# A change to a kernel

A Trainium2 kernel in raw Bass. Each change is traced through the code before it is run; then its result is given, and at the end why.

## The inputs

From the reference program:

~~~python
D_MODEL = 1024
BATCH = 1
SEQ = 128
DEPTH = 4
DEC_BATCH = 1
DEC_SEQ = 128
PAST_LEN = 128
GRID_W = 64
MIXER_KINDS = ('attn', 'mlstm', 'gla')
N_MIXERS = 3
EPS = 1e-6
ATT_HEADS = 16
ATT_KV_HEADS = 4
ATT_GROUP = ATT_HEADS // ATT_KV_HEADS
HEAD_DIM = D_MODEL // ATT_HEADS
WINDOW = 128
Q_BLOCK = 128
ROPE_BASE = 10000.0
MLSTM_HEADS = 8
MLSTM_DK = D_MODEL // MLSTM_HEADS
MLSTM_DV = 2 * D_MODEL // MLSTM_HEADS
MLSTM_CHUNK = 64
CONV_W = 3
GLA_HEADS = 4
GLA_DK = D_MODEL // 2 // GLA_HEADS
GLA_DV = D_MODEL // GLA_HEADS
GLA_GATE_RANK = 16
GLA_TAU = 16.0
GLA_CHUNK = 16
N_EXPERTS = 16
N_GROUPS = 4
EXPERTS_PER_GROUP = N_EXPERTS // N_GROUPS
TOP_K = 2
D_EXPERT = D_MODEL // 2
kernel_name = 'hybrid_dit_attn_mlstm_gla_moe_step'
~~~

The reference program's inputs, by name, type and shape:

~~~text
x_prompt: float32 [1, 128, 1024]
x_sample: float32 [1, 128, 1024]
cache_k_0: float32 [1, 128, 4, 64]
cache_v_0: float32 [1, 128, 4, 64]
state_mlstm_C_1: float32 [1, 2, 8, 256, 128]
state_mlstm_n_1: float32 [1, 2, 8, 128]
state_mlstm_m_1: float32 [1, 2, 8]
state_gla_S_2: float32 [1, 2, 4, 128, 256]
cache_k_3: float32 [1, 128, 4, 64]
cache_v_3: float32 [1, 128, 4, 64]
c: float32 [1, 1024]
c_ctx: float32 [1024]
w_mod: float32 [4, 1024, 6144]
b_mod: float32 [4, 6144]
norm1_g: float32 [4, 1024]
norm2_g: float32 [4, 1024]
final_g: float32 [1024]
router_w: float32 [1024, 16]
router_b: float32 [16]
moe_wg: float32 [4, 16, 1024, 512]
moe_wu: float32 [4, 16, 1024, 512]
moe_wd: float32 [4, 16, 512, 1024]
attn0_w_qkv: float32 [1024, 1536]
attn0_sink: float32 [16]
attn0_w_o: float32 [1024, 1024]
mlstm1_w_in: float32 [1024, 6176]
mlstm1_b_gates: float32 [32]
mlstm1_conv: float32 [3, 2048]
mlstm1_norm_g: float32 [2048]
mlstm1_w_out: float32 [2048, 1024]
gla2_w_in: float32 [1024, 3072]
gla2_w_a1: float32 [2, 1024, 16]
gla2_w_a2: float32 [2, 16, 512]
gla2_b_a: float32 [2, 512]
gla2_norm_g: float32 [1024]
gla2_w_out: float32 [1024, 1024]
attn3_w_qkv: float32 [1024, 1536]
attn3_sink: float32 [16]
attn3_w_o: float32 [1024, 1024]
~~~

## The kernel

This version passes the check below. Parts that the changes do not touch are left out, as marked.

~~~python
from contextlib import ExitStack
import numpy as np
import concourse.bass as bass
from concourse import mybir
F32 = mybir.dt.float32
I32 = mybir.dt.int32
ALU = mybir.AluOpType
ACT = mybir.ActivationFunctionType
AX = mybir.AxisListType
P = 128
D = 1024
T = 128
N2 = 2 * T
KD = D // P
DEPTH = 4
EPS = 1e-6
HEADS, KV, HD = 16, 4, 64
MH, MDK, MDV = 8, 128, 256
GH, GDK, GDV = 4, 128, 256
# ... lines 20 to 25 stand in the diff
NB = T // GB
CONST = {}
def constants():
    cols, at = [], 0
    def add(name, a):
        nonlocal at
        full = np.zeros((P, a.shape[1]), np.float32)
        full[:a.shape[0]] = a
        CONST[name] = (at, at + a.shape[1])
        cols.append(full)
        at += a.shape[1]
    i = np.arange(P)
    add("ident", np.eye(P))
    add("ones", np.ones((P, P)))
# ... lines 40 to 42 left out
    pos = np.where(f[:, None] < half, (i // 64)[None, :], (i % 64)[None, :]).astype(np.float32)
    ang = pos * inv.astype(np.float32)[f % nf][:, None]
# ... lines 45 to 72 left out
    add("code_e", np.broadcast_to(np.tile(np.arange(16.0), 3), (P, 48)))
# ... lines 74 to 78 left out
PR = {"n1": 0, "n2": 32, "fin": 64, "cc": 72, "cl": 80, "mg": 88, "gg": 104, "ba": 112,
      "bm": 128, "conv": 320, "n0": 368}
NPR = 384
def plan_chunks():
    chunks = []
    mod = lambda l, lo, hi: [("mod", l, c) for c in range(lo, hi)]
    chunks += mod(0, 0, 4)
    chunks += [("qkv", 0, 2)] + mod(0, 4, 8) + [("qkv", 0, 0)] + mod(0, 8, 12) + [("qkv", 0, 1)] + mod(1, 0, 8)
    chunks += [("wo", 0, 0), ("wo", 0, 1)]
    for l in range(DEPTH):
        if l == 1:
            for c in range(12):
                chunks += [("min", 1, c)] + (mod(2, c, c + 1) if c < 8 else [])
            chunks += [("c0", 1, 0)] + [("mout", 1, (c, r)) for c in range(2) for r in range(2)]
        if l == 2:
            for c in range(6):
                chunks += [("gin", 2, c)] + (mod(3, 2 * c, 2 * c + 2) if c < 4 else [])
            chunks += [("s0", 2, 0)] + [("gout", 2, c) for c in range(2)]
        if l == 3:
# ... lines 98 to 104 stand in the diff
def mod_count(l, c):
    return 14 * l + c + 1 + (c > 3) + (c > 9)
WARM = (8, 2, 8, 4, 8, 1)
UNITS = [(0, c) for c in range(4, 12)] + [(1, c) for c in range(4)]
# ... lines 109 to 115 left out
STEP = {name: (sem, i + 1) for sem, names in STEPS.items() for i, name in enumerate(names)}
def program(nc, I, O):
    with ExitStack() as ctx:
        def sb(name, shape, dt=F32):
            return ctx.enter_context(nc.sbuf_tensor(name, shape, dt))
        sems = {}
        def S(name):
            name = STEP[name][0] if name in STEP else name
            if name not in sems:
                sems[name] = ctx.enter_context(nc.semaphore(name))
            return sems[name]
        PS = ctx.enter_context(nc.psum_tensor("PS", [P, 8, 512], F32))
        ring = sb("ring", [P, RING, 8, 512])
        CN = sb("consts", [P, NCONST])
        PRM = sb("prm", [P, NPR])
        X = sb("X", [P, KD, N2])
        H = sb("H", [P, KD, N2])
        SQ = sb("SQ", [P, KD, N2])
        RS = sb("RS", [P, 2, N2])
        MC = sb("MC", [P, 2, 96])
        CS = sb("CS", [P, KD, 32])
        RW = sb("RW", [P, KD, NE])
        RB = sb("RB", [P, NE])
        SK = sb("SK", [P, 2, HEADS])
# ... lines 140 to 146 stand in the diff
        def shaped(v, shape):
            if len(shape) == 2:
                return v.rearrange("p (a b) -> p a b", a=shape[0])
            if len(shape) == 3:
# ... lines 151 to 154 left out
        def ar(at, *shape):
            n = int(np.prod(shape))
            assert at + n <= ARN, (at, shape)
            return shaped(arena[:, at:at + n], shape)
        def sq(at, *shape):
            return shaped(SQ[:, :, :].rearrange("p a b -> p (a b)")[:, at:at + int(np.prod(shape))], shape)
        def sm(at, *shape):
            return shaped(small[:, at:at + int(np.prod(shape))], shape)
        def c_(name):
            a, b = CONST[name]
            return CN[:, a:b]
        def prm(name, n, off=0):
            return PRM[:, PR[name] + off:PR[name] + off + n]
        def bank(b, lo=0, hi=512):
            return PS[:, b, lo:hi]
        def mod_col(l, v, k, s):
            j = (v * 8 + k) * 2 + s
            return MC[:, l % 2, j:j + 1]
        def last(ap, n):
            return ap.unsqueeze(len(ap.shape)).broadcast_to(list(ap.shape) + [n])
        def mid(ap, n):
# ... lines 176 to 195 stand in the diff
        KDUP = ar(2560, KV, 3, T)
        KC = ar(4096, 512)
        VL = ar(4608, 256)
        CV = ar(4864, 256)
# ... lines 200 to 213 left out
        mRAW = sq(0, 4, N2)
        mROW = sq(1024, 4, N2)
        mSC, mEM = sm(0, N2), sm(256, N2)
        mAC = sm(512, 2, 40)
        mQS = H[:, :, :].rearrange("p a b -> p (a b)").rearrange("p (d h t) -> p d h t", d=2, h=MH)
# ... lines 219 to 240 left out
        def serial(eng):
            count = {}
            def run(ins, sem):
                sem = STEP[sem][0] if sem in STEP else sem
                ins.then_inc(S(sem), 1)
                count[sem] = count.get(sem, 0) + 1
                eng.wait_ge(S(sem), count[sem])
            return run
        def wait(eng, sem, v):
            if not isinstance(v, int) or v > 0:
                eng.wait_ge(S(sem), v)
        def after(eng, name):
            eng.wait_ge(S(name), STEP[name][1])
        def landed(pe, n, i=0):
            pe.wait_ge(S(f"landed{n % RING}"), 16 * (n // RING + 1) + 16 * i)
            return slot_view(CHUNKS[n][0], n % RING)
        def slot_view(kind, slot):
            v = ring[:, slot].rearrange("p a b -> p (a b)")
            if kind in ("wd", ):
                return v.rearrange("p (k n) -> p k n", k=4)
            if kind == "c0":
                return v.rearrange("p (k n) -> p k n", k=32)
            if kind == "s0":
                return v[:, 0:2048].rearrange("p (k n) -> p k n", k=8)
            return ring[:, slot]
        def used(n):
            kind, l, c = CHUNKS[n]
            a = l // 3
            return {"mod": lambda: ("mod_rows", 12 * l + c + 1),
                    "qkv": lambda: ("a_kv", 2 * a + 2) if c == 2 else ("a_q", 8 * a + 4 * c + 4),
                    "wo": lambda: ("a_y", 8 * a + 4 * c + 4),
                    "min": lambda: [("l_qk", 4 * c + 4), ("l_v", 2 * c - 6), ("l_o", 4 * c - 28)][c // 4],
                    "c0": lambda: ("l_h", MH),
                    "mout": lambda: ("l_y", 4 * c[0] + 4) if c[1] else ("l_y0", c[0] + 1),
# ... lines 275 to 283 stand in the diff
            if kind == "mod":
                return cols(I["w_mod"][l], c)
            if kind == "qkv":
                return cols(I[f"attn{l}_w_qkv"], c)
            if kind == "wo":
                return cols(I[f"attn{l}_w_o"], c)
            if kind == "min":
                return cols(I["mlstm1_w_in"], c)
            if kind == "mout":
                return cols(I["mlstm1_w_out"], c[0], c[1])
            if kind == "gin":
                return cols(I["gla2_w_in"], c)
            if kind == "gout":
                return cols(I["gla2_w_out"], c)
            if kind == "c0":
                return I["state_mlstm_C_1"][0].rearrange("d h (j p) k -> p (d h j) k", p=P)
            if kind == "s0":
                return I["state_gla_S_2"][0].rearrange("d h k v -> k (d h) v")
            return expert_weights(kind, l, c)
        def expert_weights(kind, l, e):
            return I["moe_" + kind][l, bass.ds(e, 1)].rearrange("o (p k) n -> p (o k) n", p=P)
# ... lines 305 to 310 left out
        def _(sp):
            def load(n):
                kind, l, c = CHUNKS[n]
                if n == 1:
                    sp.wait_ge(S("load_p"), 16 * 12)
                    sp.wait_ge(S("load_x"), 32)
                if n >= RING:
                    wait(sp, *used(n - RING))
                sp.dma_start(slot_view(kind, n % RING), src_of(kind, l, c)).then_inc(S(f"landed{n % RING}"), 16)
            n = 0
            for l in range(DEPTH):
                while n < POS["wg", l, 0]:
# ... lines 323 to 326 left out
                sp.wait_ge(S("x"), KD * (2 * l + 2))
                sp.wait_ge(S("out"), (32, 80, 112, 144)[l])
                def weight(j, p, par, i):
                    kind = CHUNKS[n + j][0]
                    sem, count = used(n + j)
                    step = 2
                    slot = (n + j) % RING
                    if j < 2:
                        sp.wait_ge(S(f"landed{slot}"), 16 * ((n + j) // RING + par) + 32 * i)
                        dst = EXTRA[j] if par else slot_view(kind, slot)
# ... lines 337 to 343 stand in the diff
                    for par in range(2):
                        for j in range(6):
                            weight(j, 2 * i + par, par, i)
                n += 3 * NE
                sp.wait_ge(S("table"), l + 1)
                nx = sp.value_load(EXI[0:1, 16:17], min_val=0, max_val=8)
                before = sp.value_load(EXI[0:1, 17:18], min_val=1, max_val=64)
                with sp.If(nx > 0):
                    for j in range(3):
                        wait(sp, *used(n - 6 + 2 * j))
                    with sp.Fori(0, nx) as i:
                        e = sp.value_load(EXI[0:1, bass.ds(i, 1)], min_val=0, max_val=NE - 1)
                        sp.wait_ge(S("x_down"), before + i)
                        for j, w in enumerate(("wg", "wu", "wd")):
                            sp.dma_start(slot_view(w, (n - 6 + 2 * j) % RING), expert_weights(w, l, e)).then_inc(S(f"x_landed{j}"), 16)
                sp.wait_ge(S("x_down"), before + nx)
            sp.wait_ge(S("y_sb"), 4)
            sp.dma_start(O["y_prompt"][0], XR[:, 0]).then_inc(S("out"), 16)
            sp.dma_start(O["y_sample"][0], XR[:, 1]).then_inc(S("out"), 16)
            sp.wait_ge(S("out"), 16 * (4 + 3 + 2 + 2))
            for j in range(2):
                sp.wait_ge(S(f"out_C{j}"), 16 * MH)
        @block.gpsimd
        def _(pool):
# ... lines 368 to 371 left out
            for d in range(2):
                for g in range(2):
                    at = 16 * d + 8 * g
                    pool.dma_start(WGT[:, :, g, 32 * d:32 * d + 8], gates[:, :, at:at + 8]).then_inc(S("load_g"), 16)
                    pool.dma_start(BGT[32 * d:32 * d + 8, g:g + 1],
# ... lines 377 to 382 stand in the diff
            for d in range(2):
                for h in range(MH):
                    r = 8 * d + h
                    pool.tensor_copy(mN0[:, r, 32 * d + h:32 * d + h + 1], prm("n0", 1, r)).then_inc(S("n0"), 1)
            pool.wait_ge(S("x"), KD * 4)
            pool.memset(WA1, 0.0).then_inc(S("pad"), 1)
# ... lines 389 to 398 stand in the diff
            A = nc.scalar.activation
            def load(dst, src, sem):
                act.dma_start(dst, src).then_inc(S(sem), 16)
            load(CN[:, :], I["consts"], "load_c")
# ... lines 403 to 417 left out
            for a, l in enumerate((0, 3)):
# ... lines 419 to 557 left out
            def gla():
                after(act, "g_u")
                run(A(gU, PS[0:64, 4, 0:N2], ACT.Copy), "g_u_sb")
                def qk(m):
                    act.wait_ge(S("g_qk"), m + 1)
                    dst = (gQ if m < 4 else gK)[:, 2 * (m % 4):2 * (m % 4) + 2]
# ... lines 564 to 580 left out
                for i in range(2 * NB):
                    d, blk, lo, hi = gla_block(i)
# ... lines 583 to 592 left out
                for h in range(GH):
                    act.wait_ge(S("g_o"), h + 1)
                    v = bank(h).rearrange("p (j n) -> p j n", j=2)
                    run(A(gOG[:, 2 * h:2 * h + 2], v, ACT.Copy), "g_os")
# ... lines 597 to 600 left out
                run(A(mROW[0:8, 1], PS[0:8, 6, 0:N2], ACT.Sqrt, bias=c_("eps")[0:8], scale=1.0 / GDV), "g_root")
                for i in range(4):
                    act.wait_ge(S("g_s"), i + 1)
                    run(A(gSO[:, 2 * i:2 * i + 2], bank(i).rearrange("p (a b) -> p a b", a=2), ACT.Copy), "g_s_sb")
                for d in range(2):
                    load(O["S"][0, d].rearrange("h k v -> k h v"), gSO[:, 4 * d:4 * d + 4], "out")
            def moe(l):
                act.wait_ge(S("logitT"), l + 1)
                run(A(RT[0:NE, 0:N2], PS[0:NE, 5, 0:N2], ACT.Copy), "logitT_sb")
                run(A(RT[0:1, 480:481], eps1, ACT.Sigmoid), "scalar")
                act.wait_ge(S("logit"), l + 1)
                run(A(RT[:, 256:288], bank(4, 0, 32), ACT.Sigmoid), "score")
                for b in range(4):
                    if l + 1 < DEPTH and b < 3:
                        mod(l + 1, 9 + b)
# ... lines 616 to 645 stand in the diff
                with act.If(nx > 0):
                    with act.Fori(0, nx) as i:
                        act.wait_ge(S("x_up"), before + i)
                        evac(SG[0:64], PS[0:64, 4], ACT.Silu, "x_silu", before + i)
                        act.wait_ge(S("x_down"), before + i + 1)
                        evac(YS[0:64, 0:512], PS[0:64, 4], ACT.Copy, "x_part", before + i)
                        evac(YS[0:64, 512:1024], PS[0:64, 5], ACT.Copy, "x_ys", before + i)
            for c in range(4):
                mod(0, c)
            for l in range(DEPTH):
# ... lines 656 to 663 left out
                moe(l)
            norm(2 * DEPTH)
            for k in range(KD):
                act.wait_ge(S("xn"), KD * 2 * DEPTH + k + 1)
                run(A(H[:, k], H[:, k], ACT.Copy, scale=prm("fin", 1, k)), "h0")
# ... lines 669 to 673 left out
        def _(pe):
            mm, tp = pe.matmul, pe.transpose
            def group(out, pairs, sem=None, first=True, final=True, fill=None):
# ... lines 677 to 681 left out
                if sem:
                    ins.then_inc(S(sem), 1)
# ... lines 684 to 689 left out
            pe.nop().then_inc(S("x_down"), 1)
            pe.nop().then_inc(S("x_scatter"), 1)
# ... lines 692 to 702 left out
            def mod_rows(l, c):
                w = landed(pe, POS["mod", l, c])
                if l or c:
                    before = (l, c - 1) if c else (l - 1, 11)
                    pe.wait_ge(S("mod"), mod_count(*before))
# ... lines 708 to 711 left out
            def mod_cols(l, c):
                pe.wait_ge(S("mod_sb"), 12 * l + c + 1)
                rows = MPW if l and c >= 8 else MP[l]
# ... lines 715 to 717 left out
            def sumsq(n):
                pe.wait_ge(S("mod"), mod_count(0, 3) if n == 0 else mod_count((n + 1) // 2, 7) if n % 2 and n < 7 else mod_count(min(n // 2, 3), 11))
                for k in range(KD):
                    pe.wait_ge(S("sq"), KD * n + k + 1)
# ... lines 722 to 815 left out
            def out_proj(sem, base, n0, src, r):
                for c in range(2):
                    w = landed(pe, n0 + c)
                    for m in range(4 * c, 4 * c + 4):
                        if m >= 4:
                            pe.wait_ge(S("x"), KD * (r + 1) + m - 3)
                        group(bank(m % 4, 0, N2), zip(tile(w, m % 4), [src[:, k] for k in range(KD)]), sem)
            def mlstm():
# ... lines 824 to 877 left out
                pe.wait_ge(S("n0"), 16)
# ... lines 879 to 899 left out
                for h in range(MH):
                    wait(pe, "l_c_sb", h - 1)
                    for j in range(2):
                        at = MDV * h + P * j
# ... lines 904 to 911 left out
                tp(PS[0:16, 4, 128:256], mNS, ident).then_inc(S("l_nT"), 1)
# ... lines 913 to 919 left out
                for h in range(MH):
                    wait(pe, "l_hq", h - 3)
                    for j in range(2):
                        at = MDV * h + P * j
# ... lines 924 to 953 left out
            def gla():
# ... lines 955 to 984 left out
                for i in range(2 * NB):
# ... lines 986 to 989 left out
                    d, blk, lo, hi = gla_block(i)
# ... lines 991 to 1011 left out
                for h in range(GH):
                    for j in range(2):
                        at = GDV * h + P * j
# ... lines 1015 to 1044 left out
            def moe(l):
                n0 = POS["wg", l, 0]
# ... lines 1047 to 1049 left out
                for k in range(KD):
                    h_ready(n, k)
                    ins = mm(PS[0:NE, 5, 0:N2], RW[:, k], H[:, k], start=(k == 0), stop=(k == KD - 1))
                ins.then_inc(S("logitT"), 1)
                for s in range(2):
                    for c in range(2):
                        for k in range(4 * c, 4 * c + 4):
                            ins = tp(bank(2 * s + c, P * (k % 4), P * (k % 4) + P), H[:, k, T * s:T * s + T], ident)
                        ins.then_inc(S("ht"), 1)
                pe.wait_ge(S("logitT_sb"), l + 1)
                for s in range(2):
                    ins = tp(bank(4, NE * s, NE * s + NE), RT[0:NE, T * s:T * s + T], ident[0:NE, 0:NE])
# ... lines 1062 to 1065 left out
                        mod_cols(l + 1, c)
                warm(WARM[3] if l + 1 < DEPTH else WARM[4])
                pe.wait_ge(S("routed"), l + 1)
                M = RT[:, 384:416].rearrange("p (s e) -> p s e", s=2)
# ... lines 1070 to 1096 stand in the diff
                        ins = tp(bank(b, P * f, P * f + P), HID[:, P * f:P * f + P], ident)
                    ins.then_inc(S(sem), 1)
                def down(ws, j, b):
                    for f in range(4):
# ... lines 1101 to 1172 stand in the diff
                mod_rows(0, c)
                mod_cols(0, c)
            for l in range(DEPTH):
                sumsq(2 * l)
# ... lines 1177 to 1187 left out
                moe(l)
            sumsq(2 * DEPTH)
            for c in range(2):
                pe.wait_ge(S("h0"), KD * 2 * DEPTH + 4 * c + 4)
                for s in range(2):
                    for k in range(4 * c, 4 * c + 4):
                        ins = tp(bank(2 * s + c, P * (k % 4), P * (k % 4) + P), H[:, k, T * s:T * s + T], ident)
                    ins.then_inc(S("yT"), 1)
        @block.vector
        def _(v):
# ... lines 1198 to 1204 stand in the diff
                v.wait_ge(S("xT"), b + 1)
                for k in (2 * b, 2 * b + 1):
                    run(v.tensor_copy(X[:, k], bank(b, N2 * (k % 2), N2 * (k % 2) + N2)), "x")
            v.wait_ge(S("load_b"), 48)
            def mod(l, c):
# ... lines 1210 to 1212 left out
                if c in (3, 9):
                    vec, g = (1, "n1") if c == 3 else (4, "n2")
                    mv = m[:, 8 * vec:8 * vec + 8]
                    run(stt(mv, mv, 1.0, last(prm(g, 8, 8 * l), 2), ALU.add, ALU.mult), "mod")
            def norm(n, l=None, vec=None):
# ... lines 1218 to 1220 left out
                def xn(k):
                    tt(H[:, k], X[:, k], RS[:, 1], ALU.mult).then_inc(S("xn"), 1)
                xn(0)
                for k in range(KD):
                    if k + 1 < KD:
                        xn(k + 1)
                    if l is not None:
                        v.wait_ge(S("xn"), KD * n + k + 1)
                        ts(H[:, k, T:N2], H[:, k, T:N2], mod_col(l, vec + 1, k, 1), mod_col(l, vec, k, 1), ALU.mult, ALU.add).then_inc(S("h1"), 1)
            def residual(sem, base, l, vec, src):
                for m in range(KD):
                    if sem:
                        v.wait_ge(S(sem), base + m + 1)
                    y = src(m)
                    stt(X[:, m, 0:T], y[:, 0:T], mod_col(l, vec, m, 0), X[:, m, 0:T], ALU.mult, ALU.add)
                    stt(X[:, m, T:N2], y[:, T:N2], mod_col(l, vec, m, 1), X[:, m, T:N2], ALU.mult, ALU.add).then_inc(S("x"), 1)
# ... lines 1237 to 1278 left out
            def mlstm():
# ... lines 1280 to 1290 left out
                def both(dst, src, init, op1, ones_=ones):
                    for d in range(2):
                        for s in range(2):
                            rows = slice(32 * d, 32 * d + 8)
# ... lines 1295 to 1363 left out
            def gla():
# ... lines 1365 to 1385 left out
                def diff(i):
                    d, blk, lo, hi = gla_block(i)
# ... lines 1388 to 1396 left out
                for i in range(2 * NB):
                    if i + 1 < 2 * NB:
                        diff(i + 1)
                    d, blk, lo, hi = gla_block(i)
# ... lines 1401 to 1439 left out
            def moe(l):
                def two(at, n=NE):
                    return RT[:, at:at + 2 * n].rearrange("p (s e) -> p s e", s=2)
                def flat(at, n):
                    return RT[:, at:at + n]
                def go(ins, sem="dve"):
                    run(ins, sem)
                sc, sel, M, cmb, rk = two(256), two(288), two(384), two(416), two(448)
# ... lines 1448 to 1451 left out
                lo = RT[:, 528:544].rearrange("p (g a) -> p g a", a=2)
# ... lines 1453 to 1462 left out
                def best(src, prio, n, out, s0):
                    mx, eq = flat(s0, 2), flat(s0 + 8, 2 * n).rearrange("p (s e) -> p s e", s=2)
# ... lines 1465 to 1467 left out
                    go(v.tensor_reduce(mx, eq, AX.X, ALU.max))
                    go(tt(out, eq, last(mx, n), ALU.is_equal))
                gm = flat(572, 8).rearrange("p (s g) -> p s g", s=2)
                best(t1.rearrange("p (s g) -> p s g", s=2), c_("gprio"), NG, gm, 600)
                big = flat(584, 8)
                go(ts(big, flat(572, 8), 1.0, 1e30, ALU.subtract, ALU.mult))
                sg = RT[:, 288:320].rearrange("p (g e) -> p g e", e=EPG)
                go(tt(sg, sg, last(flat(572, 8), EPG), ALU.mult))
                go(tt(sg, sg, last(big, EPG), ALU.add))
                oh1, oh2 = two(640), two(672)
                best(sel, c_("prio"), NE, oh1, 720)
                if l + 1 < DEPTH:
                    mod(l + 1, 10)
                go(stt(sel, oh1, -2e30, sel, ALU.mult, ALU.add))
                best(sel, c_("prio"), NE, oh2, 720)
                go(tt(M, oh1, oh2, ALU.add), "routed")
                if l + 1 < DEPTH:
                    mod(l + 1, 11)
                go(tt(cmb, M, sc, ALU.mult))
                ws = flat(800, 2)
                go(v.tensor_reduce(ws, cmb, AX.X, ALU.add))
                go(v.reciprocal(ws, ws))
# ... lines 1490 to 1508 stand in the diff
                def by_k(hid):
# ... lines 1510 to 1546 stand in the diff
                    go(v.memset(cum, 0.0), "dve")
                go(ts(fx[:, 17:18], cum, 1.0, None, ALU.add), "dve")
# ... lines 1549 to 1564 stand in the diff
                with v.If(nx > 0):
# ... lines 1566 to 1586 stand in the diff
                v.wait_ge(S("x_scatter"), before + nx)
                residual(None, 0, l, 5, lambda m: bank(m // 2, N2 * (m % 2), N2 * (m % 2) + N2))
            for c in range(4):
                mod(0, c)
            for l in range(DEPTH):
# ... lines 1592 to 1596 left out
                moe(l)
# ... lines 1598 to 1617 left out
~~~

## The check

Each version is built for the chip and then run in the instruction-level simulator with its race detector on. The run must end, and the outputs must be finite and agree with the reference within bounds. A version can fail by a data race, a semaphore race, a deadlock, NaN or inf, wrong values, a read of memory that it has not written, or a refusal by the build. The simulator fills memory that was never written with NaN and refuses most reads of bytes that still belong to an earlier tile.

## Change 1, to the kernel above

~~~diff
--- before.py
+++ after.py
@@ -20,6 +20,7 @@
 NE, NG, EPG = 16, 4, 4
 FE = 512
 SLOTS = 64
+DENSE = 4 * T
 NPAIR = NE // 2
 RING = 6
 GB = 32
@@ -98,7 +99,7 @@
             chunks += [("qkv", 3, c) for c in (2, 0, 1)] + [("wo", 3, c) for c in range(2)]
         if l + 1 < DEPTH:
             chunks += mod(l + 1, 8, 12)
-        chunks += [(w, l, p + NPAIR * e) for p in range(NPAIR) for w in ("wg", "wu", "wd") for e in range(2)]
+        chunks += [(w, l, 2 * p + e) for p in range(NPAIR) for w in ("wg", "wu", "wd") for e in range(2)]
     return chunks
 CHUNKS = plan_chunks()
 POS = {chunk: n for n, chunk in enumerate(CHUNKS)}
@@ -140,7 +141,7 @@
         WGT = sb("WGT", [P, KD, 2, 40])
         BGT = sb("BGT", [40, 2])
         M0 = sb("M0", [40, 2])
-        EXI = sb("EXI", [1, 24], I32)
+        EXI = sb("EXI", [1, 48], I32)
         small = sb("small", [P, 640])
         ARN = 17800
         arena = sb("arena", [P, ARN])
@@ -176,20 +177,24 @@
             return ap.unsqueeze(1).broadcast_to([ap.shape[0], n, ap.shape[1]])
         ident, ones = c_("ident"), c_("ones")
         BANKS = ((4, 5), (6, 7))
+        GBANK = (0, 1, 2, 3, 6, 7, 4, 5)
         XR = ar(0, 2, 1024)
         PT = ar(4096, 3, P)
-        HT = ar(0, 2, 1024)
-        XG = ar(3072, KD, P)
-        SG = ar(4096, FE)
-        HID = ar(4608, FE)
-        HTS = ar(5120, FE // P, P)
-        WTS = ar(2048, 2, 320)
-        YS = ar(6144, 1024)
-        PB = ar(7168, 2, 2, SLOTS)
-        WB = ar(7424, 2, 2, SLOTS)
-        RT = ar(7680, 1920)
+        XD = ar(0, KD, DENSE + SLOTS)
+        SG = ar(4608, FE)
+        HID = ar(5120, FE)
+        HTS = ar(5632, FE // P, P)
+        WTS = ar(6144, 2, N2)
+        WB = ar(6656, 2, 2, SLOTS)
+        RT = ar(6912, 1920)
+        HT = sq(0, 2, 1024)
+        XG = sq(0, 2, KD, P)
+        hflat = H[:, :, :].rearrange("p a b -> p (a b)")
+        YS = hflat[:, 0:1024]
+        PD = hflat[:, 0:1024].rearrange("p (s q) -> p s q", s=2)
+        PLACE = hflat[:, 1024:1536]
         EXTRA = [ar(9608 + 4096 * e, 8, 512) for e in range(2)]
-        MPW = ar(6144, 512)
+        MPW = ar(8832, 512)
         MP = [ar(16000, 512), ar(16000, 512), ar(12288, 512), ar(15360, 512)]
         QT = ar(0, 8, N2)
         KR = ar(2048, 2, N2)
@@ -275,9 +280,9 @@
                     "gin": lambda: ("g_qk", 4 * c + 4) if c < 2 else ("g_v", 2 * c - 2) if c < 4 else ("g_r", 4 * c - 12),
                     "s0": lambda: ("g_o", GH),
                     "gout": lambda: ("g_y", 4 * c + 4),
-                    "wg": lambda: ("up", 2 * (NPAIR * l + c % NPAIR) + 1),
-                    "wu": lambda: ("up", 2 * (NPAIR * l + c % NPAIR) + 2),
-                    "wd": lambda: ("down", 2 * (NPAIR * l + c % NPAIR) + 2)}[kind]()
+                    "wg": lambda: ("up", 2 * (NPAIR * l + c // 2) + 1),
+                    "wu": lambda: ("up", 2 * (NPAIR * l + c // 2) + 2),
+                    "wd": lambda: ("down", 2 * (NPAIR * l + c // 2) + 2)}[kind]()
         def src_of(kind, l, c):
             def cols(w, j, r=0):
                 return w.rearrange("(k p) n -> p k n", p=P)[:, 8 * r:8 * r + 8, 512 * j:512 * j + 512]
@@ -337,7 +342,7 @@
                     else:
                         sp.wait_ge(S(sem), count - step + step * par + 2 * step * i)
                         dst = slot_view(kind, slot)
-                    sp.dma_start(dst, expert_weights(kind, l, p + NPAIR * (j % 2))).then_inc(S(f"landed{slot}"), 16)
+                    sp.dma_start(dst, expert_weights(kind, l, 2 * p + j % 2)).then_inc(S(f"landed{slot}"), 16)
                 for j in range(6):
                     weight(j, 1, 1, 0)
                 with sp.Fori(1, NPAIR // 2) as i:
@@ -377,6 +382,23 @@
                                    I["mlstm1_b_gates"][at:at + 8].rearrange("(h o) -> h o", o=1)).then_inc(S("load_g"), 16)
                 pool.dma_start(M0[32 * d:32 * d + 8, 1:2], I["state_mlstm_m_1"][0, d].rearrange("(h o) -> h o", o=1)).then_inc(S("load_g"), 16)
             pool.dma_start(RW[:], I["router_w"].rearrange("(k p) n -> p k n", p=P)).then_inc(S("load_g"), 16)
+            def moe(l):
+                n0 = NPAIR * l
+                pool.wait_ge(S("ht"), 4 * (l + 1))
+                pool.tensor_copy(PLACE[:, 0:N2], c_("slot1")).then_inc(S("place"), 1)
+                pool.tensor_scalar(PLACE[:, N2:DENSE], c_("slot1"), float(N2), None, ALU.add).then_inc(S("place"), 1)
+                pool.memset(XD[:, :, DENSE:DENSE + SLOTS], 0.0).then_inc(S("place"), 1)
+                pool.wait_ge(S("place"), 3 * (l + 1))
+                pool.wait_ge(S("offs"), l + 1)
+                pool.wait_ge(S("xd_act"), 4 * (l + 1))
+                pool.wait_ge(S("xd_dve"), 4 * (l + 1))
+                for p in range(NPAIR):
+                    if p >= 2:
+                        pool.wait_ge(S("up"), 2 * (n0 + p) - 2)
+                    for e in range(2):
+                        at = pool.value_load(EXI[0:1, 18 + 2 * p + e:19 + 2 * p + e], min_val=0, max_val=DENSE)
+                        pool.tensor_copy(XG[:, p % 2, :, SLOTS * e:SLOTS * e + SLOTS], XD[:, :, bass.ds(at, SLOTS)]).then_inc(S("xg"), 1)
+            moe(0)
             pool.wait_ge(S("x"), KD * 3)
             pool.memset(mN0, 0.0).then_inc(S("pad"), 1)
             pool.wait_ge(S("pad"), 5)
@@ -389,10 +411,13 @@
             pool.wait_ge(S("pad"), 6)
             for d in range(2):
                 pool.dma_start(WA1[:, :, 32 * d:32 * d + 16], I["gla2_w_a1"][d].rearrange("(k p) n -> p k n", p=P)).then_inc(S("load_a"), 16)
+            moe(1)
             pool.wait_ge(S("x"), KD * 5)
             pool.wait_ge(S("out"), 80)
             for d in range(2):
                 pool.dma_start(WA2[32 * d:32 * d + 16, :], I["gla2_w_a2"][d]).then_inc(S("load_a2"), 16)
+            moe(2)
+            moe(3)
         @block.scalar
         def _(act):
             run = serial(act)
@@ -616,30 +641,29 @@
                     act.wait_ge(S("ht"), 4 * l + b + 1)
                     rows = HT[:, b // 2].rearrange("t (k p) -> t p k", k=KD)[:, 64 * (b % 2):64 * (b % 2) + 64]
                     run(A(rows, bank(b).rearrange("t (p k) -> t p k", k=KD), ACT.Copy), "ht_sb")
+                for j in range(0, KD, 2):
+                    act.wait_ge(S("gather"), KD * l + j + 1)
+                    run(A(XD[:, j, 0:DENSE], bank(GBANK[j]), ACT.Copy), "xd_act")
                 def evac(dst, src, func, sem, value):
                     A(dst, src, func).then_inc(S(sem), 1)
                     act.wait_ge(S(sem), value)
-                def wts(n, par, b):
-                    act.wait_ge(S("turn_w"), n + 1)
-                    evac(WTS[:, par, 0:N2 + 1], bank(b, 0, N2 + 1), ACT.Copy, "wts", n + 1)
-                def pair(n, par, more=True):
+                def pair(n, par):
                     here = BANKS[par]
                     act.wait_ge(S("up"), 2 * n + 1)
                     evac(SG, bank(here[0]), ACT.Silu, "silu", n + 1)
-                    if more:
-                        wts(n + 1, 1 - par, here[1])
+                    act.wait_ge(S("turn_w"), n + 1)
+                    evac(WTS[:, par], bank(here[1], 0, N2), ACT.Copy, "wts", n + 1)
                     for j in range(2):
                         act.wait_ge(S("down"), 2 * n + j + 1)
                         evac(YS[:, 512 * j:512 * j + 512], bank(here[j]), ACT.Copy, "ys", 2 * n + j + 1)
                 n0 = NPAIR * l
-                wts(n0, 0, BANKS[0][0])
                 pair(n0, 0)
                 pair(n0 + 1, 1)
                 with act.Fori(1, NPAIR // 2 - 1) as i:
                     pair(2 * i + n0, 0)
                     pair(2 * i + (n0 + 1), 1)
                 pair(n0 + 6, 0)
-                pair(n0 + 7, 1, False)
+                pair(n0 + 7, 1)
                 act.wait_ge(S("table"), l + 1)
                 nx = act.value_load(EXI[0:1, 16:17], min_val=0, max_val=8)
                 before = act.value_load(EXI[0:1, 17:18], min_val=1, max_val=64)
@@ -1070,27 +1094,24 @@
                 mm(bank(5, 0, NE), c_("lt"), M[:, 0], start=True, stop=True)
                 mm(bank(5, NE, 2 * NE), c_("lt"), M[:, 1], start=True, stop=False)
                 mm(bank(5, NE, 2 * NE), ones, M[:, 0], start=False, stop=True)
-                mm(PS[0:1, 5, 32:48], ones[:, 0:1], M[:, 0], start=True, stop=False)
-                mm(PS[0:1, 5, 32:48], ones[:, 0:1], M[:, 1], start=False, stop=True).then_inc(S("rank"), 1)
+                mm(bank(5, 32, 48), ones, M[:, 0], start=True, stop=False)
+                mm(bank(5, 32, 48), ones, M[:, 1], start=False, stop=True).then_inc(S("rank"), 1)
                 pe.wait_ge(S("ht_sb"), 4 * (l + 1))
-                def pick(out, rows, onehot, first, final):
-                    return mm(out, rows, onehot, start=first, stop=final, skip_group_check=True)
-                def gather(banks, sem, rows=P):
-                    for k in range(KD):
-                        for s in range(2):
-                            ins = pick(bank(banks[k // 4], P * (k % 4), P * (k % 4) + rows), HT[:, s, P * k:P * k + P],
-                                       PB[:, s].rearrange("p e t -> p (e t)")[:, 0:rows], s == 0, s == 1)
+                def gather():
+                    for s in range(2):
+                        pe.wait_ge(S("pd"), 2 * l + s + 1)
+                        for k in range(KD):
+                            ins = mm(bank(GBANK[k]), HT[:, s, P * k:P * k + P], PD[:, s], start=(s == 0), stop=(s == 1), skip_group_check=True)
+                            if s:
+                                ins.then_inc(S("gather"), 1)
+                def turn_w(b, sem):
+                    for s in range(2):
+                        ins = tp(bank(b, T * s, T * s + T), WB[:, s].rearrange("p e t -> p (e t)"), ident)
                     ins.then_inc(S(sem), 1)
-                def turn_w(b, sem, rows=P):
-                    for s in range(2):
-                        tp(PS[0:rows, b, T * s:T * s + T], PB[:, s].rearrange("p e t -> p (e t)")[:, 0:rows], ident)
-                    for s in range(2):
-                        ins = mm(PS[0:rows, b, N2:N2 + 1], WB[:, s].rearrange("p e t -> p (e t)")[:, 0:rows], ones[:, 0:1], start=(s == 0), stop=(s == 1))
-                    ins.then_inc(S(sem), 1)
-                def up(ws, b, sem):
+                def up(xg, ws, b, sem):
                     for k in range(KD):
                         for e, w in enumerate(ws):
-                            ins = mm(PS[64 * e:64 * e + 64, b, :], XG[:, k, 64 * e:64 * e + 64], w[:, k], start=(k == 0), stop=(k == KD - 1))
+                            ins = mm(PS[64 * e:64 * e + 64, b, :], xg[:, k, 64 * e:64 * e + 64], w[:, k], start=(k == 0), stop=(k == KD - 1))
                     ins.then_inc(S(sem), 1)
                 def turn_h(b, sem):
                     for f in range(4):
@@ -1101,72 +1122,68 @@
                         for e, w in enumerate(ws):
                             ins = mm(PS[64 * e:64 * e + 64, b, :], HTS[:, f, 64 * e:64 * e + 64], w[:, f, 512 * j:512 * j + 512], start=(f == 0), stop=(f == 3))
                     return ins
-                def scatter(par, sem, first=False, rows=P):
-                    for t in range(8):
-                        ins = pick(bank(t // 2, N2 * (t % 2), N2 * (t % 2) + N2), YS[0:rows, P * t:P * t + P], WTS[0:rows, par, 0:N2],
-                                   first and t % 2 == 0, True)
-                    ins.then_inc(S(sem), 1)
-                def pair(n, par, i, first=False, more=True):
-                    here, there = BANKS[par], BANKS[1 - par]
+                def scatter(par, tiles, first=False, rows=P):
+                    for t in tiles:
+                        ins = mm(bank(t // 2, N2 * (t % 2), N2 * (t % 2) + N2), YS[0:rows, P * t:P * t + P], WTS[0:rows, par],
+                                 start=first and t % 2 == 0, stop=True, skip_group_check=True)
+                    return ins
+                def pair(n, par, i):
+                    here = BANKS[par]
+                    first = isinstance(i, int) and i == 0
+                    opens = isinstance(i, int) and i == 1
                     pe.wait_ge(S("xg"), 2 * n + 2)
                     for g in range(2):
                         ws = [landed(pe, n0 + 2 * g + e, i) for e in range(2)]
-                        up(EXTRA if g == 0 and par else ws, here[g], "up")
+                        up(XG[:, par], EXTRA if g == 0 and par else ws, here[g], "up")
                     if not first:
                         pe.wait_ge(S("ys"), 2 * n)
-                        scatter(1 - par, "scatter", first=(isinstance(i, int) and i == 1))
+                        scatter(1 - par, range(4), opens)
                     pe.wait_ge(S("hid"), n + 1)
                     turn_h(here[0], "turn_h")
-                    if more:
-                        pe.wait_ge(S("pw"), 8 * n + 16)
-                        turn_w(here[1], "turn_w")
-                        gather(there, "gather")
+                    pe.wait_ge(S("pw"), 4 * n + 4)
+                    turn_w(here[1], "turn_w")
+                    if not first:
+                        scatter(1 - par, range(4, 8), opens).then_inc(S("scatter"), 1)
                     pe.wait_ge(S("hts"), n + 1)
                     ws = [landed(pe, n0 + 4 + e, i) for e in range(2)]
                     down(ws, 0, here[0]).then_inc(S("down"), 1)
-                    if more:
-                        pe.wait_ge(S("wts"), n + 2)
+                    pe.wait_ge(S("wts"), n + 1)
                     down(ws, 1, here[1]).then_inc(S("down"), 1)
                 q0 = NPAIR * l
                 if l + 1 < DEPTH:
                     pe.wait_ge(S("mod"), mod_count(l + 1, 11))
                 warm(WARM[5])
-                pe.wait_ge(S("pw"), 8 * q0 + 4)
-                gather(BANKS[1], "gather")
-                pe.wait_ge(S("pw"), 8 * (q0 + 1))
-                turn_w(BANKS[0][0], "turn_w")
-                pe.wait_ge(S("wts"), q0 + 1)
-                pair(q0, 0, 0, first=True)
+                gather()
+                pair(q0, 0, 0)
                 pair(q0 + 1, 1, 1)
                 with pe.Fori(1, NPAIR // 2 - 1) as i:
                     pair(2 * i + q0, 0, 2 * i)
                     pair(2 * i + (q0 + 1), 1, 2 * i + 1)
                 pair(q0 + 6, 0, 6)
-                pair(q0 + 7, 1, 7, more=False)
+                pair(q0 + 7, 1, 7)
                 pe.wait_ge(S("ys"), 2 * (q0 + 8))
-                scatter(1, "scatter")
+                scatter(1, range(8)).then_inc(S("scatter"), 1)
                 pe.wait_ge(S("table"), l + 1)
                 nx = pe.value_load(EXI[0:1, 16:17], min_val=0, max_val=8)
                 before = pe.value_load(EXI[0:1, 17:18], min_val=1, max_val=64)
                 with pe.If(nx > 0):
                     with pe.Fori(0, nx) as i:
-                        pe.wait_ge(S("x_pw"), before + i)
-                        gather((6, 7), "x_gather", 64)
-                        turn_w(5, "x_turn_w", 64)
+                        pe.wait_ge(S("x_pw"), 2 * before + 2 * i + 1)
+                        turn_w(5, "x_turn_w")
                         pe.wait_ge(S("x_xg"), before + i)
                         pe.wait_ge(S("x_wts"), before + i)
                         for j in range(2):
                             pe.wait_ge(S(f"x_landed{j}"), 16 * before + 16 * i)
-                            up([slot_view("wg", (n0 + 42 + 2 * j) % RING)], 4 + j, ("x_up", "x_up2")[j])
+                            up(XG[:, 0], [slot_view("wg", (n0 + 42 + 2 * j) % RING)], 4 + j, ("x_up", "x_up2")[j])
                         pe.wait_ge(S("x_hid"), before + i)
                         turn_h(6, "x_turn_h")
                         pe.wait_ge(S("x_hts"), before + i)
                         pe.wait_ge(S("x_landed2"), 16 * before + 16 * i)
-                        down([slot_view("wd", (n0 + 46) % RING)], 0, 4)
-                        down([slot_view("wd", (n0 + 46) % RING)], 1, 5).then_inc(S("x_down"), 1)
-                        pe.wait_ge(S("scatter"), q0 + 8)
+                        ws = [slot_view("wd", (n0 + 46) % RING)]
+                        down(ws, 0, 4)
+                        down(ws, 1, 5).then_inc(S("x_down"), 1)
                         pe.wait_ge(S("x_ys"), before + i)
-                        scatter(0, "x_scatter", rows=64)
+                        scatter(0, range(8), rows=64).then_inc(S("x_scatter"), 1)
             for c in range(4):
                 if c == 0:
                     pe.wait_ge(S("x"), 8)
@@ -1198,7 +1215,6 @@
             run = serial(v)
             tt, ts, stt = v.tensor_tensor, v.tensor_scalar, v.scalar_tensor_tensor
             run(v.memset(PT, 0.0), "zero_rows")
-            v.nop().then_inc(S("x_p"), 3)
             after(v, "prmT")
             run(v.tensor_copy(PRM[:, :], bank(4, 0, NPR)), "prm")
             for b in range(4):
@@ -1490,19 +1506,31 @@
                 go(tt(cmb, cmb, last(ws, NE), ALU.mult))
                 v.wait_ge(S("rank"), l + 1)
                 go(stt(rk, bank(5, 0, 2 * NE).rearrange("p (s e) -> p s e", s=2), 1.0, M, ALU.add, ALU.mult))
-                cnt = RT[0:1, 804:820]
-                go(v.tensor_copy(cnt, PS[0:1, 5, 32:48]))
+                cnt, cum_e, off = RT[:, 804:820], RT[:, 976:992], RT[:, 992:1008]
+                go(v.tensor_copy(cnt, bank(5, 32, 48)))
+                go(v.tensor_tensor_scan(cum_e, ones[:, 0:16], cnt, 0.0, ALU.mult, ALU.add))
+                go(tt(off, cum_e, cnt, ALU.subtract))
+                pos, at = two(1840), two(1880)
+                go(tt(at, M, mid(off, 2), ALU.mult))
+                go(tt(pos, rk, at, ALU.add))
+                far, near = RT[:, 1872:1874], RT[:, 1874:1876]
+                go(v.tensor_reduce(far, pos, AX.X, ALU.max))
+                go(v.tensor_reduce(near, pos, AX.X, ALU.add))
+                go(tt(near, near, far, ALU.subtract))
+                v.wait_ge(S("place"), 3 * (l + 1))
+                for s in range(2):
+                    go(ts(PD[:, s], PLACE, far[:, s:s + 1], None, ALU.is_equal))
+                    go(stt(PD[:, s], PLACE, near[:, s:s + 1], PD[:, s], ALU.is_equal, ALU.add), "pd")
+                go(v.tensor_copy(EXI[0:1, 18:34], off[0:1]), "offs")
                 S1 = c_("slot1")
-                def slots(e, s, y, lo, weighted):
+                def slots(e, s, y, lo):
                     r, c = [t[:, s, e:e + 1] if isinstance(e, int) else t[:, s, bass.ds(e, 1)] for t in (rk, cmb)]
-                    if weighted:
-                        return ts(WB[:, s, y], lo, r, c, ALU.is_equal, ALU.mult)
-                    return ts(PB[:, s, y], lo, r, None, ALU.is_equal)
+                    return ts(WB[:, s, y], lo, r, c, ALU.is_equal, ALU.mult)
                 def weights(p, n):
                     wait(v, "turn_w", n)
-                    for j in range(8):
-                        slots(p + NPAIR * (j // 2 % 2), j % 2, j // 2 % 2, S1[:, 0:SLOTS], j >= 4).then_inc(S("pw"), 1)
-                    v.wait_ge(S("pw"), 8 * n + 8)
+                    for j in range(4):
+                        slots(2 * p + j // 2, j % 2, j // 2, S1[:, 0:SLOTS]).then_inc(S("pw"), 1)
+                    v.wait_ge(S("pw"), 4 * n + 4)
                 def copy(dst, src, sem, value):
                     v.tensor_copy(dst, src).then_inc(S(sem), 1)
                     v.wait_ge(S(sem), value)
@@ -1510,37 +1538,34 @@
                     return hid.rearrange("s (k q) -> s q k", k=FE // P)
                 def row(x):
                     return x.rearrange("s (q k) -> s q k", k=FE // P)
-                def xg(n, banks):
-                    v.wait_ge(S("gather"), n + 1)
-                    for j in range(2):
-                        copy(XG[:, 4 * j:4 * j + 4], bank(banks[j]).rearrange("p (k t) -> p k t", k=4), "xg", 2 * n + j + 1)
-                def pair(n, par, more=True):
-                    here, there = BANKS[par], BANKS[1 - par]
+                def pair(n, par):
+                    here = BANKS[par]
                     v.wait_ge(S("up"), 2 * n + 2)
                     v.wait_ge(S("silu"), n + 1)
-                    v.wait_ge(S("wts"), n + 1)
-                    stt(by_k(HID), row(SG), WTS[:, par, N2:N2 + 1], row(bank(here[1])), ALU.mult, ALU.mult).then_inc(S("hid"), 1)
+                    tt(by_k(HID), row(SG), row(bank(here[1])), ALU.mult).then_inc(S("hid"), 1)
                     v.wait_ge(S("hid"), n + 1)
                     v.wait_ge(S("turn_h"), n + 1)
                     copy(HTS, bank(here[0]).rearrange("p (f t) -> p f t", f=4), "hts", n + 1)
-                    if more:
-                        xg(n + 1, there)
                 n0 = NPAIR * l
+                for j in range(1, KD, 2):
+                    v.wait_ge(S("gather"), KD * l + j + 1)
+                    go(v.tensor_copy(XD[:, j, 0:DENSE], bank(GBANK[j])), "xd_dve")
                 weights(0, n0)
-                xg(n0, BANKS[1])
-                weights(1, n0 + 1)
                 fl, cu = RT[0:1, 832:880], RT[0:1, 880:928]
                 for b in range(3):
-                    go(ts(RT[0:1, 832 + 16 * b:848 + 16 * b], cnt, 64.0 * (b + 1), None, ALU.is_gt), "dve")
+                    go(ts(RT[0:1, 832 + 16 * b:848 + 16 * b], cnt[0:1], 64.0 * (b + 1), None, ALU.is_gt), "dve")
                 go(v.tensor_tensor_scan(cu, ones[0:1, 0:48], fl, 0.0, ALU.mult, ALU.add), "dve")
                 go(tt(fl, fl, cu, ALU.mult), "dve")
                 eq = RT[0:1, 1024:1408].rearrange("p (j i) -> p j i", j=8)
                 ec = RT[0:1, 1408:1792].rearrange("p (j i) -> p j i", j=8)
                 go(tt(eq, mid(fl, 8), last(c_("j1")[0:1], 48), ALU.is_equal), "dve")
-                fx = RT[0:1, 1792:1816]
-                for j, code in enumerate(("code_e", "code_b")):
-                    go(tt(ec, eq, mid(c_(code)[0:1], 8), ALU.mult), "dve")
-                    go(v.tensor_reduce(fx[:, 8 * j:8 * j + 8], ec, AX.X, ALU.add), "dve")
+                fx = RT[0:1, 1792:1834]
+                first = RT[0:1, 928:976]
+                go(tt(first.rearrange("p (b e) -> p b e", b=3), c_("code_b")[0:1].rearrange("p (b e) -> p b e", b=3), mid(off[0:1], 3), ALU.add), "dve")
+                for at, code in ((0, c_("code_e")[0:1]), (8, c_("code_b")[0:1]), (34, first)):
+                    go(tt(ec, eq, mid(code, 8), ALU.mult), "dve")
+                    go(v.tensor_reduce(fx[:, at:at + 8], ec, AX.X, ALU.add), "dve")
+                go(v.tensor_copy(EXI[0:1, 34:42], fx[:, 34:42]), "dve")
                 go(v.tensor_copy(fx[:, 16:17], cu[:, 47:48]), "dve")
                 cum = sm(632, 8)[0:1, 0:1]
                 if l == 0:
@@ -1549,16 +1574,17 @@
                 go(tt(cum, cum, cu[:, 47:48], ALU.add), "dve")
                 go(v.tensor_copy(EXI[0:1, 0:18], fx[:, 0:18]), "table")
                 pair(n0, 0)
+                weights(1, n0 + 1)
+                pair(n0 + 1, 1)
                 weights(2, n0 + 2)
-                pair(n0 + 1, 1)
-                weights(3, n0 + 3)
                 with v.Fori(1, NPAIR // 2 - 1) as i:
                     pair(2 * i + n0, 0)
+                    weights(2 * i + 1, 2 * i + (n0 + 1))
+                    pair(2 * i + (n0 + 1), 1)
                     weights(2 * i + 2, 2 * i + (n0 + 2))
-                    pair(2 * i + (n0 + 1), 1)
-                    weights(2 * i + 3, 2 * i + (n0 + 3))
                 pair(n0 + 6, 0)
-                pair(n0 + 7, 1, False)
+                weights(7, n0 + 7)
+                pair(n0 + 7, 1)
                 nx = v.value_load(EXI[0:1, 16:17], min_val=0, max_val=8)
                 before = v.value_load(EXI[0:1, 17:18], min_val=1, max_val=64)
                 v.wait_ge(S("scatter"), n0 + 8)
@@ -1566,21 +1592,18 @@
                     with v.Fori(0, nx) as i:
                         e = v.value_load(EXI[0:1, bass.ds(i, 1)], min_val=0, max_val=NE - 1)
                         lo = v.value_load(EXI[0:1, bass.ds(i + 8, 1)], min_val=64, max_val=192)
+                        at = v.value_load(EXI[0:1, bass.ds(i + 34, 1)], min_val=0, max_val=DENSE)
                         v.wait_ge(S("x_scatter"), before + i)
-                        for j in range(4):
-                            ins = slots(e, j % 2, 0, S1[:, bass.ds(lo, SLOTS)], j >= 2).then_inc(S("x_p" if j < 3 else "x_pw"), 1)
-                            if j < 3:
-                                v.wait_ge(S("x_p"), 4 * before + 4 * i + j)
-                            else:
-                                v.wait_ge(S("x_pw"), before + i)
+                        slots(e, 0, 0, S1[:, bass.ds(lo, SLOTS)]).then_inc(S("x_pw"), 1)
+                        v.wait_ge(S("x_pw"), 2 * before + 2 * i)
+                        slots(e, 1, 0, S1[:, bass.ds(lo, SLOTS)]).then_inc(S("x_pw"), 1)
+                        v.wait_ge(S("x_pw"), 2 * before + 2 * i + 1)
+                        copy(XG[:, 0, :, 0:SLOTS], XD[:, :, bass.ds(at, SLOTS)], "x_xg", before + i)
                         v.wait_ge(S("x_turn_w"), before + i)
-                        copy(WTS[0:64, 0, 0:N2 + 1], PS[0:64, 5, 0:N2 + 1], "x_wts", before + i)
-                        v.wait_ge(S("x_gather"), before + i)
-                        for j, (sem, count) in enumerate((("x_p", 4 * before + 4 * i + 3), ("x_xg", before + i))):
-                            copy(XG[:, 4 * j:4 * j + 4, 0:64], bank(6 + j).rearrange("p (k t) -> p k t", k=4)[:, :, 0:64], sem, count)
+                        copy(WTS[0:64, 0], PS[0:64, 5, 0:N2], "x_wts", before + i)
                         v.wait_ge(S("x_up2"), before + i)
                         v.wait_ge(S("x_silu"), before + i)
-                        stt(by_k(HID[0:64]), row(SG[0:64]), WTS[0:64, 0, N2:N2 + 1], row(PS[0:64, 5]), ALU.mult, ALU.mult).then_inc(S("x_hid"), 1)
+                        tt(by_k(HID[0:64]), row(SG[0:64]), row(PS[0:64, 5]), ALU.mult).then_inc(S("x_hid"), 1)
                         v.wait_ge(S("x_hid"), before + i)
                         v.wait_ge(S("x_turn_h"), before + i)
                         copy(HTS[:, :, 0:64], bank(6).rearrange("p (f t) -> p f t", f=4)[:, :, 0:64], "x_hts", before + i)
~~~

### Trace

1. Diff, in order.
- `DENSE` = 512. Expert order becomes `2 * p + e` in `plan_chunks`, and `used` follows with `c // 2`. EXI grows to 48.
- Arena: XD, SG, HID, HTS, WTS, WB, RT and MPW move. HT and XG share SQ. PD, YS and PLACE lie in H.
- SP: expert index in `weight`.
- Pool: new `moe(l)` using `place`, `offs`, `xd_act`, `xd_dve`, `up`, `xg`.
- ACT: copies GBANK[0,2,4,6] into XD; `wts` moves inside `pair`.
- PE: counts on all partitions, dense `gather` into eight banks, `turn_w`, split `scatter`, new overflow loop.
- DVE: the `v.nop()` on `x_p` is removed; offsets, PD, odd XD copies, four slot masks per pair, new overflow table and loop with `x_pw`.

2. Do the new arena views overlap? XD 0..4608 (8*576), SG ..5120, HID ..5632, HTS ..6144, WTS ..6656, WB ..6912, RT ..8832, MPW 8832..9344, EXTRA from 9608. They are disjoint. Inside RT: `first` 928..976, `cum_e` 976..992, `off` 992..1008, `eq` from 1024, `fx` 1792..1834, `pos` 1840..1872, `far` and `near` ..1876, `at` 1880..1912. All are below 1920. EXI uses 0..42 of 48.

3. Is the weight order consistent? For p=3, the chunks are experts 6 and 7; `used` gives 6//2 = 7//2 = 3; SP loads `2 * p + j % 2`; `weights(3, ...)` masks `2 * p + j // 2`, with j//2 = 0,0,1,1. Names and counts agree.

4. Is H free when Pool writes PLACE? Pool waits `ht` at 4(l+1), the last transposes on PE, which follow the router matmuls reading H. The Trainium skill (TensorE: Matmul & The Clock Gate) states that matmuls complete in program order, so these reads are finished. PD is written after `place` reaches 3(l+1). YS shares PD's bytes, but ACT writes YS only after `down`, which follows all of `gather`.

5. Does the dense placement compute the right thing? `cnt` is on 128 partitions through `ones`; the scan gives inclusive sums and `off` subtracts `cnt`. With counts 30, 40, ..., `off` is 0, 30, 70. A token of rank 5 in expert 1 has rk 6 and pos 36, which matches PLACE column 35 = 30 + 5. Two picks per token give `far` and `near`. 256 tokens times 2 fill columns 0..511, and Pool zeroes 512..575. A window at 512 ends at 576, inside XD. Spare slots hold other tokens, finite, with weight 0 in WB. The value is sound.

6. PSUM during gather. Each bank gets start at s=0 and accumulation at s=1, one group per bank, 512 columns. Banks 0..3 are free after `ht_sb`; bank 5 is read by DVE before `pd`; bank 4's logits are read before `routed`, and PE waits for the last `mod`. ACT waits `gather` at 8l+1, 3, 5, 7 and DVE at 8l+2, 4, 6, 8, one producer in order. The first `up` into bank 4 waits `xg`, which Pool raises after both XD counts. No collision shows here.

7. XG over HT in SQ. Pool waits `xd_act` and `xd_dve` at 4(l+1), hence all eight gather results and the end of HT reads. Reuse at p=2 waits `up` 2(n0+2)-2 = 2n0+2, the two ups of pair 0. At p=7 it is 2n0+12, pair 5. `xg` reaches 2n+2 for pair n, as PE asks.

8. Steady pair. `turn_w` writes here[1] after `hid` n+1, so the up result is consumed; `pw` 4n+4 matches four increments per pair. ACT reads it into WTS, and `down` j=1 waits `wts` n+1. WTS[par] is rewritten at n+2 after PE has issued the scatter of n in pair n+1, ahead of `turn_w` n+2. WB is rewritten after `turn_w` n. The order holds for pairs 0, 1, 4 and 7. HID drops the weight because WTS now carries it.

9. Do earlier mixer buffers still have readers when XD and RT are written? XD[7] covers 4032..4608, which meets `KC = ar(4096, 512)`. Whether an output DMA reads KC, and which wait covers it, stands in left-out lines. The mixer contents under the new RT and MPW are likewise left out, so this step decides nothing.

10. Overflow table. `before` comes from `fx[:, 17:18]` = `cum` + 1, with `cum` zeroed at l=0, so the first `before` is 1. `first` adds `code_b` (64, 128 or 192) to `off`; a block exists only if the count exceeds that, so `at` is at most 511. EXI[34:42] is written before `table` and read later on DVE after a serial wait.

11. Overflow loop counts, first trip, before=1, i=0. `x_scatter` is 1 from PE's `pe.nop()`, so `before + i` = 1 passes. DVE issues slots for s=0 with `.then_inc(S("x_pw"), 1)`: one increment. It then runs `v.wait_ge(S("x_pw"), 2 * before + 2 * i)`, which is 2. Is there a seed of 1 on `x_pw`? The old loop raised it once per trip and waited `before + i` = 1, so a seed there would have let that wait and PE's pass before the mask landed. The old offset was carried by `v.nop().then_inc(S("x_p"), 3)`: 3+1 = 4 = 4*before. That line is removed, and no seed for `x_pw` is added. The value is 1 and the demand is 2.

12. Can anything else supply the missing increment? The second slots instruction is behind the wait on the same queue. PE only waits on `x_pw`, at 2*1+0+1 = 3, while even both increments of that trip give 2. ACT waits `x_up` and SP waits `x_down`. Nobody raises `x_pw`, so DVE, PE, ACT and SP stop. In a later trip the need is also one above the supply.

13. Is the loop entered? It needs an expert with more than 64 of 512 picks in one of four layers, with a mean of 32. Both picks come from one group of four experts, and all tokens share the modulation, which favours skew. The router data is not printed, so entry is likely rather than proved.

14. Weighing. The dense path, its banks and its reuse counts close. The arena overlap with mixer outputs remains undecided. The firm fault is the `x_pw` count, met on every schedule once any expert overflows: DVE holds at 2 with value 1. The forecast is a hang in the first layer that has an overflow block.

Verdict before the run: it deadlocks (chance of passing: 10 in 100).

### Result

The version deadlocked.

~~~text
DeadlockException: Deadlock detected!
simulate(): machine quiescent with 10 timeline(s) still parked — deadlock:
  Core 0: DVE waits for an instruction of its own.
  The program has branches, so an instruction said to be still to come may never run.
  Core 0: DVE is stuck at I-13449 (FusedRegOps, just before kernel.py:1528): x_pw (Sem232) is 1 and must be >= 2. DVE I-13006 (TensorScalarPtr, kernel.py:1528) adds 1 on each pass of its loop, and DVE is stuck in that loop at I-13449; 1 more instruction would add to it.
  Core 0: PE is stuck at I-9618 (Matmult, kernel.py:1109): x_pw (Sem232) is 1 and must be >= 3. DVE I-13006 (TensorScalarPtr, kernel.py:1528) adds 1 on each pass of its loop, and DVE is stuck in that loop at I-13449; 1 more instruction would add to it.
  Core 0: PL is stuck at I-13113 (EventSemaphore, just after kernel.py:400): barrier_Pool_Activation_PE_DVE_SP_gather (Sem96) is 0 and must be >= 4. DVE I-13108 (Drain, just after kernel.py:1238) would add 1, but comes 42 instructions after I-13449, where DVE is stuck; 3 more instructions would add to it.
  Core 0: SP is stuck at I-870 (EventSemaphore, just before kernel.py:366): x_down (Sem117) is 1 and must be >= 2. PE I-9662 (Matmult, kernel.py:1123) would add 1, but comes 33 instructions after I-9618, where 
~~~

## Trying a fix

Steps 11 and 12 found it: DVE sits at `x_pw` 1 against 2, PE at 1 against 3, with `before` 1 and `i` 0. A seed of 1 on `x_pw`, where the `x_p` seed stood, fits all three waits; the other printed `x_` counts agree.

~~~diff
--- before.py
+++ after.py
@@ -1216,4 +1216,5 @@
             tt, ts, stt = v.tensor_tensor, v.tensor_scalar, v.scalar_tensor_tensor
             run(v.memset(PT, 0.0), "zero_rows")
+            v.nop().then_inc(S("x_pw"), 1)
             after(v, "prmT")
             run(v.tensor_copy(PRM[:, :], bank(4, 0, NPR)), "prm")
~~~

With the seed, trip number `before + i` starts at 2(before+i)-1, reaches 2(before+i) after the first mask and one more after the second, exactly what DVE and PE await. The next trip's increments follow `x_scatter`, hence PE's wait, so no count is passed early. The overflow body beyond the masks now runs for the first time; its reuse of WB, XG, WTS and bank 5 traces as ordered. A fault in that unrun part or in values remains the risk. Chance of passing: 88 in 100.

The patched version passed the check.

The run confirms that the seeded counts let the overflow loop finish and that the outputs agree; it does not cover router data that would fill other overflow blocks. The patch cures the fault: it adds one increment and no wait, so it gives up nothing of change 1. Lowering the three waits on `x_pw` by one would be another place to mend.

## Why change 1 failed

The code gives the rule: a wait needs enough increments ahead of it. Before the change, `v.nop().then_inc(S("x_p"), 3)` matched the four `x_p` increments per trip, and `x_pw`, raised once per trip, needed no seed. A chip would hang too: the Trainium skill (Debugging Trainium Hangs) lists unsatisfiable semaphore waits as a cause. No run on a chip is shown.

The trace in hindsight. The forecast was right, and by the real cause; steps 11 and 12 decided it. One remark in step 13 is false: the tokens do not all share the modulation, since `residual` uses `mod_col(l, vec, m, 0)` for columns 0 to T and `mod_col(l, vec, m, 1)` for the rest. The verdict does not rest on it.

Step 13 left entry into the overflow loop as likely. The message settles it, since DVE is stuck inside that loop. Step 9 rested on left-out lines about `KC` and the mixer buffers. The patched version keeps that layout and passed the simulator with its race detector, which settles the doubt for the check but not for a chip. Step 6 also leaned partly on left-out lines for the banks used by `mod`.

To carry over. When a change moves a cumulative count to another semaphore or alters its increments per trip, recompute the first trip's value at every waiter. Where a seeding `nop` is deleted, check that the new waits need no seed or that something else supplies it.
